# Early preparation of the weight-block differences: workers share one queue of jobs, and the borrowed activation slots are handed back through a claim

A Trainium2 kernel in Tile, reviewed for correctness before it was run.

## The reference

~~~python
import jax, jax.numpy as jnp
from jax import lax
import numpy as np
D_MODEL = 2048
BATCH = 1
SEQ = 256
DEPTH = 2
N_MIXERS = 2
N_LAYERS_A = (DEPTH + N_MIXERS - 1) // N_MIXERS
N_LAYERS_B = DEPTH // N_MIXERS
CHUNK = 64
EPS = 1e-6
A_HEADS = 8
A_DV = D_MODEL // A_HEADS
A_DK = A_DV // 2
A_QK = A_HEADS * A_DK
A_V = A_HEADS * A_DV
A_IN = 2 * A_QK + 2 * A_V + 4 * A_HEADS
B_EXPAND = 128
B_HEADS = D_MODEL // B_EXPAND
B_DK = B_EXPAND
B_DV = D_MODEL // B_HEADS
B_F = B_HEADS * B_DK
B_V = B_HEADS * B_DV
B_IN = 3 * B_F + 2 * B_V
D_FF = 5504
CONV_W = 3
kernel_name = "hybrid_mlstm_hgrn2_convglu_encoder"
def rmsnorm(x, g):
    xf = x.astype(jnp.float32)
    xf = xf * lax.rsqrt(jnp.mean(xf * xf, axis=-1, keepdims=True) + EPS)
    return xf.astype(x.dtype) * g
def head_rmsnorm(y, g, n_heads):
    b, s, w = y.shape
    yf = y.astype(jnp.float32).reshape(b, s, n_heads, w // n_heads)
    yf = yf * lax.rsqrt(jnp.mean(yf * yf, axis=-1, keepdims=True) + EPS)
    return yf.reshape(b, s, w).astype(y.dtype) * g
def to_chunks(t):
    b, s = t.shape[0], t.shape[1]
    t = t.reshape((b, s // CHUNK, CHUNK) + t.shape[2:])
    perm = (1, 0, 3, 2) + tuple(range(4, t.ndim))
    return t.transpose(perm)
def from_chunks(t):
    nc, b, h, l, d = t.shape
    return t.transpose(1, 0, 3, 2, 4).reshape(b, nc * l, h, d)
def _mlstm_chunk(carry, xs):
    c_st, n_st, m_st = carry
    q, k, v, ig, lf = xs
    L = q.shape[2]
    b = jnp.cumsum(lf, axis=-1)
    g_tot = b[..., -1]
    lower = jnp.tril(jnp.ones((L, L), dtype=bool))
    d = jnp.where(lower, b[..., :, None] - b[..., None, :] + ig[..., None, :], -jnp.inf)
    m_inter = b + m_st[..., None]
    m_t = jnp.maximum(jnp.max(d, axis=-1), m_inter)
    s = jnp.einsum('bhtk,bhsk->bhts', q, k) * jnp.exp(d - m_t[..., None])
    w_inter = jnp.exp(m_inter - m_t)
    num = jnp.einsum('bhts,bhsv->bhtv', s, v) + w_inter[..., None] * jnp.einsum('bhtk,bhvk->bhtv', q, c_st)
    den = jnp.sum(s, axis=-1) + w_inter * jnp.einsum('bhtk,bhk->bht', q, n_st)
    h = num / jnp.maximum(jnp.abs(den), jnp.exp(-m_t))[..., None]
    a = g_tot[..., None] - b + ig
    m_new = jnp.maximum(g_tot + m_st, jnp.max(a, axis=-1))
    w_s = jnp.exp(a - m_new[..., None])
    decay = jnp.exp(g_tot + m_st - m_new)
    c_st = decay[..., None, None] * c_st + jnp.einsum('bhs,bhsv,bhsk->bhvk', w_s, v, k)
    n_st = decay[..., None] * n_st + jnp.einsum('bhs,bhsk->bhk', w_s, k)
    return (c_st, n_st, m_new), h
def mlstm_direction(q, k, v, ig, lf):
    b, _, h, dk = q.shape
    dv = v.shape[-1]
    init = (jnp.zeros((b, h, dv, dk), jnp.float32), jnp.zeros((b, h, dk), jnp.float32),
            jnp.zeros((b, h), jnp.float32))
    xs = (to_chunks(q), to_chunks(k), to_chunks(v), to_chunks(ig), to_chunks(lf))
    _, out = lax.scan(_mlstm_chunk, init, xs)
    return from_chunks(out)
def mlstm_mixer(hn, w_in, b_gate, head_g, w_out):
    b, s, _ = hn.shape
    p = hn @ w_in
    q, k, v, o, gates = jnp.split(p, [A_QK, 2 * A_QK, 2 * A_QK + A_V, 2 * A_QK + 2 * A_V], axis=-1)
    gates = (gates + b_gate).astype(jnp.float32).reshape(b, s, 4, A_HEADS)
    ig_f, lf_f = gates[:, :, 0], jax.nn.log_sigmoid(gates[:, :, 1])
    ig_b, lf_b = gates[:, :, 2], jax.nn.log_sigmoid(gates[:, :, 3])
    q = q.astype(jnp.float32).reshape(b, s, A_HEADS, A_DK) * (A_DK ** -0.5)
    k = k.astype(jnp.float32).reshape(b, s, A_HEADS, A_DK)
    v = v.astype(jnp.float32).reshape(b, s, A_HEADS, A_DV)
    fl = lambda t: jnp.flip(t, axis=1)
    y = mlstm_direction(q, k, v, ig_f, lf_f) + fl(mlstm_direction(fl(q), fl(k), fl(v), fl(ig_b), fl(lf_b)))
    y = y.reshape(b, s, A_V).astype(hn.dtype)
    y = head_rmsnorm(y, head_g, A_HEADS) * jax.nn.sigmoid(o)
    return y @ w_out
def _hgrn_chunk(s_st, xs):
    q, k, lf, v = xs
    L = q.shape[2]
    b = jnp.cumsum(lf, axis=2)
    lower = jnp.tril(jnp.ones((L, L), dtype=bool))
    rel = jnp.where(lower[:, :, None], b[:, :, :, None, :] - b[:, :, None, :, :], -jnp.inf)
    attn = jnp.einsum('bhtsk,bhsk->bhts', jnp.exp(rel) * q[:, :, :, None, :], k)
    o = jnp.einsum('bhts,bhsv->bhtv', attn, v) + jnp.einsum('bhtk,bhkv->bhtv', q * jnp.exp(b), s_st)
    b_end = b[:, :, -1]
    s_st = jnp.exp(b_end)[..., None] * s_st + jnp.einsum('bhsk,bhsv->bhkv', k * jnp.exp(b_end[:, :, None] - b), v)
    return s_st, o
def hgrn_direction(q, k, lf, v):
    b, _, h, dk = q.shape
    dv = v.shape[-1]
    init = jnp.zeros((b, h, dk, dv), jnp.float32)
    _, out = lax.scan(_hgrn_chunk, init, (to_chunks(q), to_chunks(k), to_chunks(lf), to_chunks(v)))
    return from_chunks(out)
def hgrn_mixer(hn, w_in, lb, head_g, w_out):
    b, s, _ = hn.shape
    p = hn @ w_in
    q, i, g, f_f, f_b = jnp.split(p, [B_F, B_F + B_V, B_F + 2 * B_V, 2 * B_F + 2 * B_V], axis=-1)
    log_lb, log_1mlb = jnp.log(lb), jnp.log1p(-lb)
    def gate(f):
        f = f.astype(jnp.float32)
        log_f = jnp.logaddexp(log_lb, log_1mlb + jax.nn.log_sigmoid(f))
        k = (1.0 - lb) * jax.nn.sigmoid(-f)
        return (k.reshape(b, s, B_HEADS, B_DK), log_f.reshape(b, s, B_HEADS, B_DK))
    k_f, lf_f = gate(f_f)
    k_b, lf_b = gate(f_b)
    q = q.astype(jnp.float32).reshape(b, s, B_HEADS, B_DK)
    v = i.astype(jnp.float32).reshape(b, s, B_HEADS, B_DV)
    fl = lambda t: jnp.flip(t, axis=1)
    y = hgrn_direction(q, k_f, lf_f, v) + fl(hgrn_direction(fl(q), fl(k_b), fl(lf_b), fl(v)))
    y = y.reshape(b, s, B_V).astype(hn.dtype)
    y = head_rmsnorm(y, head_g, B_HEADS) * jax.nn.silu(g)
    return y @ w_out
def conv_glu(hn, w_up, conv_w, conv_b, w_down):
    u = hn @ w_up
    a, v = jnp.split(u, 2, axis=-1)
    s = a.shape[1]
    pad = CONV_W // 2
    ap = jnp.pad(a, ((0, 0), (pad, pad), (0, 0)))
    c = conv_b
    for j in range(CONV_W):
        c = c + ap[:, j:j + s] * conv_w[j]
    return (jax.nn.gelu(c, approximate=False) * v) @ w_down
def setup_inputs(seed: int = 0) -> dict:
    key = jax.random.key(seed)
    ks = jax.random.split(key, 20)
    f32 = jnp.float32
    nrm = lambda k, shape, scale: jax.random.normal(k, shape, f32) * scale
    i_bias = -3.0 + 0.1 * jax.random.normal(ks[0], (N_LAYERS_A, 2, A_HEADS), f32)
    f_bias = jnp.linspace(3.0, 6.0, A_HEADS, dtype=f32) + 0.1 * jax.random.normal(ks[1], (N_LAYERS_A, 2, A_HEADS), f32)
    b_gate = jnp.stack([i_bias[:, 0], f_bias[:, 0], i_bias[:, 1], f_bias[:, 1]], axis=1).reshape(N_LAYERS_A, 4 * A_HEADS)
    return {
        "x": jax.random.normal(ks[2], (BATCH, SEQ, D_MODEL), f32),
        "norm_mix_g": 1.0 + nrm(ks[3], (DEPTH, D_MODEL), 0.02),
        "norm_ffn_g": 1.0 + nrm(ks[4], (DEPTH, D_MODEL), 0.02),
        "mlstm_w_in": nrm(ks[5], (N_LAYERS_A, D_MODEL, A_IN), D_MODEL ** -0.5),
        "mlstm_b_gate": b_gate,
        "mlstm_head_g": 1.0 + nrm(ks[6], (N_LAYERS_A, A_V), 0.02),
        "mlstm_w_out": nrm(ks[7], (N_LAYERS_A, A_V, D_MODEL), A_V ** -0.5),
        "hgrn_w_in": nrm(ks[8], (N_LAYERS_B, D_MODEL, B_IN), D_MODEL ** -0.5),
        "hgrn_lb": nrm(ks[9], (DEPTH, B_F), 0.5),
        "hgrn_head_g": 1.0 + nrm(ks[10], (N_LAYERS_B, B_V), 0.02),
        "hgrn_w_out": nrm(ks[11], (N_LAYERS_B, B_V, D_MODEL), B_V ** -0.5),
        "ffn_w_up": nrm(ks[12], (DEPTH, D_MODEL, 2 * D_FF), D_MODEL ** -0.5),
        "ffn_conv_w": nrm(ks[13], (DEPTH, CONV_W, D_FF), CONV_W ** -0.5),
        "ffn_conv_b": nrm(ks[14], (DEPTH, D_FF), 0.02),
        "ffn_w_down": nrm(ks[15], (DEPTH, D_FF, D_MODEL), D_FF ** -0.5),
        "final_g": 1.0 + nrm(ks[16], (D_MODEL,), 0.02),
    }
def reference(x, norm_mix_g, norm_ffn_g, mlstm_w_in, mlstm_b_gate, mlstm_head_g, mlstm_w_out,
              hgrn_w_in, hgrn_lb, hgrn_head_g, hgrn_w_out, ffn_w_up, ffn_conv_w, ffn_conv_b,
              ffn_w_down, final_g):
    sm = jax.nn.softmax(hgrn_lb.astype(jnp.float32), axis=0)
    lower_bounds = jnp.cumsum(sm, axis=0) - sm[0]
    h = x
    for layer in range(DEPTH):
        j = layer // N_MIXERS
        hn = rmsnorm(h, norm_mix_g[layer])
        if layer % N_MIXERS == 0:
            mix = mlstm_mixer(hn, mlstm_w_in[j], mlstm_b_gate[j], mlstm_head_g[j], mlstm_w_out[j])
        else:
            mix = hgrn_mixer(hn, hgrn_w_in[j], lower_bounds[layer], hgrn_head_g[j], hgrn_w_out[j])
        h = h + mix
        h = h + conv_glu(rmsnorm(h, norm_ffn_g[layer]), ffn_w_up[layer], ffn_conv_w[layer],
                         ffn_conv_b[layer], ffn_w_down[layer])
    return rmsnorm(h, final_g)
_drawn_inputs = setup_inputs
def setup_inputs(seed=0):
    import zlib
    import numpy as np
    out = dict(_drawn_inputs(seed))
    spreads = {}
    factors = {'mlstm_head_g': 3.77,
     'hgrn_head_g': 21.318,
     'ffn_conv_b': 3.556,
     'final_g': 8.444,
     'norm_ffn_g': 3.522}
    for name, (base, spread) in spreads.items():
        noise = np.random.default_rng([zlib.crc32(name.encode()), seed]).standard_normal(out[name].shape)
        drawn = base * np.exp(spread * noise) if base else spread * noise
        out[name] = __import__('jax').numpy.asarray(drawn.astype(out[name].dtype))
    for name, factor in factors.items():
        out[name] = (out[name] * factor).astype(out[name].dtype)
    return out
~~~

## The kernel before

This version passed the check below.

Parts that the change does not touch are left out, as marked.

~~~python
from contextlib import ExitStack
import numpy as np
import concourse.bass as bass
import concourse.tile as tile
from concourse import mybir
F32 = mybir.dt.float32
F32R = mybir.dt.float32r
I32 = mybir.dt.int32
AF = mybir.ActivationFunctionType
ALU = mybir.AluOpType
PSUM = bass.MemoryType.PSUM
P = 128
T = 256
D = 2048
KT = D // P
FT = 5504 // P
FA = 22
FB = FT - FA
AH = 8
BH = 16
EPS = 1e-6
QSCALE = 128 ** -0.5
BIG = 1.0e4
NEG = -3.0e38
_COLS = [
# ... lines 26 to 32 left out
NPP = _n
STEP = 1.9
SPREAD = 2.4
LOOK = 3
RAW = 3
WB = 4
MORE = 2
MIX = 5
LEAD = 48
TEMP = 3
GATES = 4 * AH
SEVEN = (1, 2, 3, 4, 6, 7, 8, 9), (1, 2, 3, 4, 5, 6, 7)
EARLY = 4
END = 3
SCRATCH = 4096
SEVEN_MIX = (2, 4, 6)
QUAD = 32
TMS = (0, 4, 8, 11, 15, 18, 21)
LEVELS = (1, 2, 4, 8, 16, 32, 64)
FINE = 5
C_ID, C_MF, C_MB, C_SUM, C_LV = 0, 128, 384, 640, 768
NCST = C_LV + FINE * QUAD
def trunk_kernel(ctx, tc, xT, x_d, fg_d, pp_d, cst_d, w_gate, w_first, w_aq, w_ak, w_av, w_ao, w_aout, w_ao2,
# ... lines 56 to 58 left out
    keep = ctx.enter_context(tc.tile_pool(name="keep", bufs=1))
    wpool = ctx.enter_context(tc.tile_pool(name="wpool", bufs=1))
    ev = ctx.enter_context(tc.tile_pool(name="ev", bufs=1))
    psm = ctx.enter_context(tc.tile_pool(name="psm", bufs=4, space=PSUM))
    psa = ctx.enter_context(tc.tile_pool(name="psa", bufs=4, space=PSUM))
    pp = keep.tile([P, NPP], F32, name="pp")
    cst = keep.tile([P, NCST], F32, name="cst")
    ones = keep.tile([P, T], F32, name="ones")
    pad = keep.tile([P, 8], F32, name="pad")
    hmx = keep.tile([P, 2], F32, name="mhalf")
    hm = keep.tile([P, 2, D], F32, name="hm")
# ... lines 70 to 73 left out
    def aux(name):
        return psa.tile([P, 512], F32, tag="aux", name=name)
# ... lines 76 to 98 left out
    class Chunk:
        def __init__(self, kind, src, nk, x, done, before=None, last=False, swap=(), first=False, paced=False):
            self.last, self.swap, self.first, self.paced = last, swap, first, paced
            self.kind, self.src, self.nk, self.x, self.done, self.before = kind, src, nk, x, done, before
# ... lines 103 to 105 left out
    def load_raw(src, b0, b1, start=nc.sync.dma_start):
        raw = wpool.tile([P, 2048], F32, tag="raw", bufs=RAW, name="raw")
        start(raw[:, :b1 - b0], src[:, b0:b1])
        return raw
    def split_weights(chunks):
        def parts(r, m, pin=lambda ins: ins, more=None):
            where, bufs = wpool, WB
            if more is not None:
                turns["w"] += 1
                if turns["w"] % 3 == 0:
                    where, bufs = more, MORE
            wh, wl = (where.tile([P, 1024], F32R, tag=n, bufs=bufs, name=n) for n in ("wh", "wl"))
            pin(act.copy(wh[:, :m], r))
            pin(dve.tensor_tensor(wl[:, :m], r, wh[:, :m].bitcast(F32), ALU.subtract))
            return wh, wl
        first, loaded = chunks[0], []
        raws = first.load(loaded, chunks[1])
        for k in range(KT):
            if k == 0:
                first.x(0, pin)
            wh, wl = parts(raws[k], 512, pin)
            if k:
                first.x(k, pin)
            yield wh, wl, 1
        for ch in chunks[1:]:
            if ch.kind == "st":
                yield from split_squares(ch, parts)
                continue
            total = ch.nk * ch.width
            for b0 in range(0, total, 2048):
                b1 = min(total, b0 + 2048)
                raw = loaded.pop(0) if loaded else load_raw(ch.src, b0, b1, late if ch.paced else nc.sync.dma_start)
                for c0 in range(0, b1 - b0, 1024):
                    m = min(1024, b1 - b0 - c0)
                    at = b0 + c0 if ch is chunks[1] else total
                    if at == 0:
                        first.gate()
                    if at < LOOK * 1024:
                        wh, wl = parts(raw[:, c0:c0 + m], m, pin)
                    elif ch is chunks[2] and b0 == c0 == 0:
                        wh, wl = parts(raw[:, c0:c0 + m], m, first.behind_v)
                    else:
                        wh, wl = parts(raw[:, c0:c0 + m], m)
                    if at == (LOOK - 1) * 1024:
                        first.sums()
                    yield wh, wl, m // ch.width
    def temporary(pool_, name):
        ff = pool_.name == "ff"
        return pool_.tile([P, 1536], F32, tag="avc" if ff else name, bufs=TEMP if ff else 2, name=name)
    def split_squares(ch, parts):
        units, raws, kept = (ch.nk + 1) // 2, {}, {}
        side.until(lambda: all(ch.waits))
        def raw(u):
            if u not in raws and u < units:
                n = 1536 if u in ch.stored else min(2048, 1024 * ch.nk - 2048 * u)
                raws[u] = load_raw(ch.src, 2048 * u, 2048 * u + n)
# ... lines 162 to 173 left out
        for u in range(units):
            r = raw(u)
            yield *parts(r[:, 0:1024], 1024, more=ch.pool), 1
            if u + 1 in ch.seven and u + 1 not in ch.stored:
                combine(u + 1)
            if u in ch.seven:
# ... lines 180 to 184 left out
    def banks():
        return [psm.tile([P, 512], F32, tag="mm", name="mm") for _ in range(2)]
    def squares_by_seven(ch, fetch, ready):
# ... lines 188 to 191 left out
        def product(ps, x, w, stop):
            (xh, xl), (wh, wl) = x, w
            for i, (a, b) in enumerate(((xh, wh), (xh, wl), (xl, wh))):
                pe.matmul(ps, a, b, start=id(ps) not in begun, stop=stop and i == 2)
                begun.add(id(ps))
        def half(x, t):
# ... lines 198 to 200 left out
        def ending(u0):
            while len(ready) < ch.nk - 2 * u0:
                fetch()
            for t in range(2):
                c, left = (C11, C12, C21, C22)[2 * t:2 * t + 2], iter(ready)
                for k in range(2 * u0, ch.nk, 2):
                    p = next(left)[:2]
                    x0, end = half(ch.x(k), t), k + 2 >= ch.nk
                    product(c[0], x0, block(p, 0), end)
                    if k + 1 == ch.nk:
                        product(c[1], x0, block(p, 1), end)
                        break
                    q, x1 = next(left)[:2], half(ch.x(k + 1), t)
                    product(c[1], x1, block(p, 1), False)
                    product(c[0], x1, block(q, 0), end)
# ... lines 216 to 218 left out
        for u in range(units):
            if ch.last and u == units - END:
                ending(u)
                held.pop()
# ... lines 223 to 234 left out
            def products(*them):
                for ps, x, w in them:
                    product(ps, x, w, u == last and ps in psm_)
                    side.tick(0.65)
            def piece():
# ... lines 240 to 264 left out
    def stream(chunks):
        pieces = split_weights(chunks)
        ready = []
        def fetch():
            p = next(pieces, None)
            if p is not None:
                ready.append(p)
        for _ in range(LOOK):
            fetch()
        for ch in chunks:
# ... lines 275 to 280 left out
            k = 0
            while k < ch.nk:
                fetch()
                wh, wl, n = ready.pop(0)
# ... lines 285 to 301 left out
                for kk in range(n):
# ... lines 303 to 305 left out
                    ops = [(t, i) for t in range(2) for i in range(3)]
                    if ch.first and st:
                        ops.sort(key=lambda o: (0, 2, 1)[o[1]])
                    for t, i in ops:
                        a, w = ((0, wh), (0, wl), (T, wh))[i]
                        pe.matmul(ps[t], x[:, a + t * P:a + (t + 1) * P], w[:, c], start=st and i == 0, stop=sp and i == 2)
                    side.tick(1.3)
                    k += 1
            ch.done(ps)
    def split(dst, src, gcol, pin=lambda ins: ins):
        pin(act.activation(dst[:, 0:T], src, AF.Copy, scale=gcol))
        pin(dve.scalar_tensor_tensor(dst[:, T:2 * T], src, gcol, dst[:, 0:T].bitcast(F32), ALU.mult, ALU.subtract))
    def fm_sum(mp, ps, dst):
        b = mp.tile([P, T], F32, tag="b", bufs=3, name="b")
# ... lines 320 to 329 left out
    class Norm:
# ... lines 331 to 333 left out
        def take(self, k, src, g=None, *pin):
            self.xs[k] = keep.tile([P, 2 * T], F32R, tag=f"xt{k}", name=f"xt{k}")
            split(self.xs[k], src, col(self.g, self.o + k) if g is None else g, *pin)
        def squares(self, c, pin=lambda ins: ins):
            if c == 0:
                self.ss = ev.tile([P, 2, 4], F32, tag="ss8", bufs=2, name="ss8")
            cs = slice(512 * c, 512 * c + 512)
            for t in range(2):
                square(hm[:, t, cs], self.ss[:, t, c:c + 1], pin)
        def total(self, pin=lambda ins: ins):
            ss = self.ss
            pin(dve.tensor_tensor(ss[:, :, 0:2], ss[:, :, 0:2], ss[:, :, 2:4], ALU.add))
# ... lines 346 to 349 left out
        def turn(self, c):
            yield 2.5
            while held and not held[-1].rest:
                yield 1.0
            for k0 in (4 * c, 4 * c + 2):
                pz = psm.tile([P, 512], F32, tag="mm", name="pz") if held else aux("pz")
# ... lines 356 to 366 left out
        def finish(self):
            sums = [self.ss[:, t, 0:1] for t in range(2)]
            rc = ev.tile([P, 2], F32, tag="rc", bufs=2, name="rc")
# ... lines 370 to 373 left out
        def spread(self):
            dg = ev.tile([P, T], F32, tag="dg", bufs=1, name="dg")
            for t in range(2):
                dve.tensor_scalar(dg[:, t * P:(t + 1) * P], ident, self.rc_[:, t:t + 1], None, ALU.mult)
            pr = aux("pr")
            for t in range(2):
                pe.matmul(pr[:, t * P:(t + 1) * P], ones[:, 0:P], dg[:, t * P:(t + 1) * P], start=True, stop=True)
            self.R_ = ev.tile([P, T], F32, tag="R", bufs=2, name="R")
            act.copy(self.R_, pr[:, 0:T])
        @property
        def R(self):
            side.until(lambda: self.R_ is not None)
            return self.R_
        @property
        def rc(self):
            side.until(lambda: self.rc_ is not None)
            return self.rc_
        def x(self, k):
            side.until(lambda: self.xs[k] is not None)
            return self.xs[k]
    class FinalNorm:
        def begin(self, mp):
            small = mp.tile([P, 64], F32, name="fss")
            self.ss = small[:, 0:8].rearrange("p (a b) -> p a b", a=2)
            self.rc = small[:, 8:10]
        def load(self):
            self.g = [keep.tile([P, 512], F32, tag=f"xt{c}", name=f"fg{c}") for c in range(4)]
# ... lines 401 to 417 left out
        def half(self, ps, t):
# ... lines 419 to 424 left out
            last = keep.tile([P, 512], F32, tag=f"xt{4 + t}", name="fl")
# ... lines 426 to 435 left out
    def square(src, total, pin=lambda ins: ins):
        jk = ev.tile([P, 512], F32, tag="jk", bufs=1, name="jk")
        pin(act.activation(jk, src, AF.Square, accum_out=total))
    def head_scale(ss, width):
        rs = ev.tile([P, 2], F32, tag="rs", bufs=6, name="rs")
# ... lines 441 to 443 left out
    def project(wsrc, nk, x, norm):
        def done(c):
            def f_(ps):
                for t in range(2):
                    h = hm[:, t, 512 * c:512 * c + 512]
                    dve.tensor_tensor(h, h, ps[t], ALU.add)
                if norm is not None:
                    norm.add(c)
            return f_
        return [Chunk("tm", wsrc(c), nk, x, done(c)) for c in range(4)]
    def slot(j, name, more=None):
        where = keep if j < KT else more
        return where.tile([P, 2 * T], F32R, tag=f"yt{j}", name=f"{name}{j}")
    def token_sums(mp, i, a, b, S, last=None):
        m = 384 if last else 512
        sx = mp.tile([P, 2 * m], F32R, tag=f"sx{i}", name="sx")
# ... lines 460 to 468 left out
    def pair(src, nk, c0, x, sums, norm, seven):
# ... lines 470 to 472 left out
        def mid(ps):
            P1, P6, P7, P5 = ps
            u = ev.tile([P, 512], F32, tag="jk", bufs=1, name="u")
# ... lines 476 to 484 left out
        def done(ps):
            for c in range(2):
                for t in range(2):
                    h = part(t, c)
                    dve.tensor_tensor(h, h, ps[2 * t + c], ALU.add)
                if norm is not None and c == 0:
                    norm.add(c0)
            if norm is not None:
                side.push(second())
        def second():
# ... lines 495 to 500 left out
    def subtract(blocks, pause):
        B11, B22, B21, B12 = blocks
        for x, y, out in ((B12, B22, B22), (B12, B11, B12), (B11, B22, B11), (B21, B11, B21)):
            while turns["busy"]:
                yield 0.6
            dve.tensor_tensor(out, x, y, ALU.subtract)
            yield pause
    def prepare(tiles, todo, first, period, finished):
        loaded = []
        def load(i):
            if i < len(todo):
                r = tiles(i)
                for j in range(2):
                    late(r[j], todo[i][0][:, j * 1024:(j + 1) * 1024])
                loaded.append(r)
        yield first
        load(0)
        for i, (_, dst) in enumerate(todo):
            yield period / 2
            load(i + 1)
            yield from subtract([loaded[i][j // 2][:, j % 2 * 512:(j % 2 + 1) * 512] for j in range(4)], period / 24)
            for j in range(2):
                nc.sync.dma_start(dst[:, j * 1024:(j + 1) * 1024], loaded[i][j])
            yield period / 3
        finished.append(True)
    early = ([], []), ([], [])
    def prepare_early(layer, places):
        todo, finished = early[layer]
        left, running = list(todo), [True] * len(places)
        assert sum(n for _, n, _, _ in places) == len(todo)
        def one(place, n, first, period):
            yield first
            for _ in range(n):
                src, dst = left.pop(0)
                r = [place(j) for j in range(4)]
                for j in range(4):
                    late(r[j], src[:, j * 512:(j + 1) * 512])
                yield period * 0.45
                yield from subtract(r, 0.6)
                yield period * 0.3
                for j in range(4):
                    nc.sync.dma_start(dst[:, j * 512:(j + 1) * 512], r[j])
                yield period * 0.25 - 2.4
            running.pop()
            if not running:
                finished.append(True)
        for p in places:
            side.push(one(*p))
    def in_pool(mp):
        return lambda j: mp.tile([P, 512], F32, tag=f"p{j}", name="praw")
    def in_slots(k):
        return lambda j: keep.tile([P, 512], F32, tag=f"yt{k + j}", name="praw")
    def store(ch, src, u, todo):
        ch.stored[u] = tscr[turns["t"]]
        turns["t"] += 1
        todo.append((src[:, 2048 * u:2048 * (u + 1)], ch.stored[u]))
    def mixed(w, w2, x, norm, close, layer=None):
        c0, _, _, c3 = project(lambda c: w[c // 3], KT, x, norm)
        op, SX, first = ExitStack(), {}, c0.done
        def sums(u):
            side.until(lambda: u in SX)
            return SX[u]
        two = pair(w2, KT, 1, x, sums, norm, SEVEN_MIX)
        if layer is not None:
            for u in SEVEN_MIX:
                store(two, w2, u, early[layer][0])
# ... lines 567 to 575 left out
        def done(ps):
            side.drain()
            close()
            two.pool = op.enter_context(tc.tile_pool(name="op", bufs=1))
            two.pool.tile([P, LEAD], F32, name="lead")
            first(ps)
            side.push(token())
        c0.done, c3.before = done, op.close
        return [c0, two, c3]
    def mlstm(norm, nxt):
        YT = [None] * KT
        H = 64
        stack, startup = ExitStack(), ExitStack()
        sp = startup.enter_context(tc.tile_pool(name="sp", bufs=1))
        gx = sp.tile([P, KT + KT * T], F32, name="gx")
        wg = sp.tile([P, KT * GATES], F32, name="wg")
# ... lines 592 to 594 left out
        def load(loaded, follower):
            raws = [keep.tile([P, 512], F32, tag=f"yt{k}", name=f"raw{k}") for k in range(KT)]
# ... lines 597 to 609 left out
            for b in (0, 2048):
                r = wpool.tile([P, 2048], F32, tag="raw", bufs=RAW, name="raw")
# ... lines 612 to 620 left out
        def first_x(k, pin=None):
            if pin is not None:
                norm.take(k, hx[:, k], gx[:, k:k + 1], pin)
            return norm.xs[k]
        def begin():
            c = stack.enter_context(tc.tile_pool(name="cols", bufs=1))
            box["cc"] = c.tile([P, 2, H], F32, name="cc")
            box["emn"] = c.tile([P, 2, H], F32, name="emn")
            mp = box["mp"] = stack.enter_context(tc.tile_pool(name="ml", bufs=1))
            box["V"] = [mp.tile([P, 2, 2, 258], F32R, name=name) for name in ("Vh", "Vl")]
# ... lines 631 to 633 left out
        def gates(gs):
            with tc.tile_pool(name="gt", bufs=1) as gp:
                R = norm.R
                gz = gp.tile([P, T], F32, name="gz")
# ... lines 638 to 641 left out
                xf = gp.tile([H, T], F32, tag="xf", name="xf")
                e = gp.tile([H, T], F32, name="e")
                u = gp.tile([H, T], F32, tag="u", name="u")
                l = gp.tile([H, T], F32, tag="l", name="l")
                lf = gp.tile([H, T], F32, name="lf")
# ... lines 647 to 656 left out
                B = gp.tile([H, T], F32, tag="l", name="B")
# ... lines 658 to 664 left out
                C = gp.tile([H, T + 2], F32, name="C")
                M = gp.tile([H, T + 2], F32, tag="u", name="M")
                m = gp.tile([H, T], F32, tag="xf", name="m")
# ... lines 668 to 688 left out
        def two_parts(ps, name, scale=None):
            z = box["mp"].tile([P, T], F32, tag="qk", bufs=2, name="qk")
            zs = box["mp"].tile([P, 2 * T], F32R, tag=name, bufs=2, name=name)
# ... lines 692 to 695 left out
        def weights(hd):
            mp, cc = box["mp"], box["cc"]
            Mb = mp.tile([P, 2, T], F32, tag="Mb", bufs=2, name="Mb")
            for dr in range(2):
                r = dr * 32 + hd
                pool.dma_start(Mb[:, dr], mscr[r:r + 1].broadcast_to([P, T]))
            W = mp.tile([P, 768], F32, tag="W", bufs=2, name="W")
            for lo, hi, s, dr, t0, mk in segs:
                cs = cc[:, s, dr * 32 + hd:dr * 32 + hd + 1]
                dve.scalar_tensor_tensor(W[:, lo:hi], Mb[:, dr, t0:t0 + hi - lo], cs, mk, ALU.subtract, ALU.max)
            act.activation(W, W, AF.Exp, scale=-1.0)
            return W
        def head(st, j):
            mp, emn = box["mp"], box["emn"]
            hd = 2 * st["pr"] + j
            turns["busy"] += 1
            q, k, V, W = st["q"][j], st["k"][j], st["V"], st["W"][j]
            S = aux("S")
# ... lines 714 to 718 left out
            Wh = mp.tile([P, 768], F32R, tag="Wh", bufs=2, name="Wh")
            Wl = mp.tile([P, 768], F32R, tag="Wl", bufs=2, name="Wl")
# ... lines 721 to 723 left out
            y = mp.tile([P, 2, T], F32, tag="y", bufs=2, name="y")
            for t, dr, terms in ((0, 0, ((0, 0),)), (0, 1, ((384, 0), (512, 1))),
# ... lines 726 to 728 left out
                for i, (w, v) in enumerate(parts):
                    pe.matmul(pn[:, 0:258], w, v, start=(i == 0), stop=(i == len(parts) - 1))
                rd = mp.tile([P, 1], F32, tag="rd", bufs=4, name="rd")
                act.activation(rd, pn[:, 256:257], AF.Abs)
                dve.tensor_tensor(rd, rd, emn[:, t, dr * 32 + hd:dr * 32 + hd + 1], ALU.max)
                dve.reciprocal(rd, rd)
                if dr == 0:
# ... lines 736 to 738 left out
                yield 1.3
            ss = mp.tile([P, 2], F32, tag="ss", bufs=2, name="ss")
            for t in range(2):
                jk = ev.tile([P, 512], F32, tag="jk", bufs=1, name="jk")
                act.activation(jk[:, 0:T], y[:, t], AF.Square, accum_out=ss[:, t:t + 1])
            st["y"][j] = (y, head_scale(ss, 256))
            turns["busy"] -= 1
        def finish(st):
            for j in range(2):
                while st["y"][j] is None:
                    yield
                y, rs = st["y"][j]
                turns["busy"] += 1
                pz = aux("pz")
                for t in range(2):
                    dve.scalar_tensor_tensor(y[:, t], y[:, t], rs[:, t:t + 1], st["sg"][:, t, j * T:(j + 1) * T],
                                             ALU.mult, ALU.mult)
                yield
                for t in range(2):
                    for v in range(2):
                        pe.transpose(pz[:, v * T + t * P:v * T + (t + 1) * P], y[:, t, v * P:(v + 1) * P], ident)
                for v in range(2):
                    i = 2 * (2 * st["pr"] + j) + v
                    YT[i] = slot(i, "ya")
                    split(YT[i], pz[:, v * T:(v + 1) * T], col("a_head_g", i))
# ... lines 764 to 766 left out
        for pr in range(AH // 2):
            st = dict(pr=pr, y=[None, None], W=[None, None])
            def done_v(ps, pin=lambda ins: ins, st=st):
                Vh, Vl = box["V"]
                for t in range(2):
# ... lines 772 to 776 left out
            def done_q(ps, st=st):
                st["q"] = [two_parts(ps[j], "q", QSCALE) for j in range(2)]
                for j in range(2):
                    st["W"][j] = weights(2 * st["pr"] + j)
            def done_k(ps, st=st):
                st["k"] = [two_parts(ps[j], "k") for j in range(2)]
                for j in range(2):
                    side.push(head(st, j))
            def done_o(ps, st=st):
                sg = box["mp"].tile([P, 2, 512], F32, tag="sg", bufs=1, name="sg")
# ... lines 787 to 796 left out
            def done_first(ps, done_v=done_v):
                pq = aux("pq")
                for k in range(KT):
                    o = k % 4 * GATES
                    pin(pe.matmul(pq[o:o + GATES, 0:T], gw[:, k], hx[:, k], start=k < 4, stop=k >= KT - 4))
                gs = ev.tile([P, T], F32, tag="gs", name="gs")
                act.copy(gs, pq[:, 0:T])
                startup.close()
                begin()
                norm.finish()
                done_v(ps, note)
                side.push(start(gs))
                prepare_early(0, ((in_slots(12), 5, 40.0, 40.0), (in_slots(8), 3, 45.0, 48.0),
                                  (in_pool(box["mp"]), 4, 58.0, 52.0)))
            last = {}
            def note(ins):
                last[ins.ins.engine] = ins.ins.name
                return pin(ins)
            def behind_v(ins):
                tc.add_manual_dep(ins.ins, last[ins.ins.engine],
                                  mybir.DependencyInfo(mybir.DependencyClass.NoSync, mybir.DependencyReason.DATA),
                                  reason="order")
                return ins
            def start(gs):
                yield 6.0
                norm.spread()
                yield 1.0
                gates(gs)
            if pr == 0:
                chunks.append(Chunk("tm", w_first, KT, first_x, done_first, first=True))
                chunks[0].load, chunks[0].gate, chunks[0].sums, chunks[0].behind_v = load, gate, sums, behind_v
            else:
                chunks.append(Chunk("tm", w_av[pr - 1], KT, norm.x, done_v, paced=True))
            chunks.append(Chunk("fm", w_aq[pr], KT, norm.x, done_q, swap=((), (2,), (1,), (2,))[pr], paced=pr > 0))
            chunks.append(Chunk("fm", w_ak[pr], KT, norm.x, done_k, paced=pr > 0))
            chunks.append(Chunk("tm", w_ao[pr], KT, norm.x, done_o, paced=pr > 0))
        def yx(k):
            side.until(lambda: YT[k] is not None)
            return YT[k]
        return chunks + mixed(w_aout, w_ao2, yx, nxt, stack.close)
    def hgrn(norm, nxt):
        YT = [None] * KT
        stack = ExitStack()
        box = {}
        def begin():
            mp = box["mp"] = stack.enter_context(tc.tile_pool(name="hg", bufs=1))
            late(cst[:, C_LV:], cst_d[:, C_LV:])
            prepare_early(1, ((in_pool(mp), 9, 30.0, 44.0), (in_slots(8), 6, 45.0, 50.0), (in_slots(4), 3, 60.0, 52.0)))
            box["turn"] = 0
            lb = box["lb"] = mp.tile([P, KT], F32, name="lb")
            oml = box["oml"] = mp.tile([P, KT], F32, name="oml")
            t0 = mp.tile([P, 2, KT], F32, name="t0")
            t1 = mp.tile([P, KT], F32, name="t1")
            raw = pp[:, OFF["lb"]:OFF["lb"] + 2 * KT].rearrange("p (a b) -> p a b", a=2)
            dve.tensor_tensor(t1, raw[:, 0], raw[:, 1], ALU.max)
            for i in range(2):
                dve.tensor_tensor(t0[:, i], raw[:, i], t1, ALU.subtract)
            act.activation(t0, t0, AF.Exp)
            dve.tensor_tensor(t1, t0[:, 0], t0[:, 1], ALU.add)
            dve.reciprocal(t1, t1)
# ... lines 857 to 865 left out
        def take(hd, what, ps):
            mp = box["mp"]
            st = heads[hd]
            if what == 0:
                st["q"] = mp.tile([P, T], F32, tag="q", bufs=2, name="q")
                fm_scaled(mp, ps, norm.R, st["q"], box["oml"][:, hd:hd + 1])
                st["QK"] = mp.tile([P, 1280], F32, tag="QK", bufs=2, name="QK")
                st["G"] = mp.tile([P, 768], F32, tag="G0", bufs=2, name="G")
# ... lines 874 to 876 left out
            KZ, QZ, G = st["QK"][:, 0:512], st["QK"][:, 640:1152], st["G"]
            z = mp.tile([P, T], F32, tag="z", bufs=2, name="z")
# ... lines 879 to 882 left out
            act.activation(kz, z, AF.Sigmoid, scale=-1.0)
            act.activation(g, g, AF.Identity, bias=lb[:, hd:hd + 1], scale=oml[:, hd:hd + 1])
            pool.tensor_tensor(QZ[:, (1 - dr) * T:(2 - dr) * T], st["q"], g, ALU.mult)
            if dr == 0:
                pool.tensor_copy(G[:, 512:768], g)
            else:
                st["ks"] = mp.tile([P, T], F32, tag="ks", bufs=2, name="ks")
                pool.tensor_tensor(st["ks"], KZ[:, 0:T], KZ[:, T:2 * T], ALU.add)
                side.push(head(hd))
        def head(hd):
            mp = box["mp"]
            st = heads[hd]
            while hd and "done" not in heads[hd - 1]:
                yield 0.3
            QK = st["QK"]
            KZ, QZ = QK[:, 0:640], QK[:, 640:1280]
            q, ks, G = st["q"], st["ks"], st["G"]
            AT = mp.tile([P, 4, P], F32, tag="AT", bufs=2, name="AT")
            AD = mp.tile([P, 2, QUAD], F32, tag="AD", bufs=2, name="AD")
            def gather(h):
                i = box["turn"] % (4 + MIX)
                box["turn"] += 1
                if i < 4:
                    m = keep.tile([P, 2, T], F32, tag=f"yt{KT - 4 + i}", name=f"kq{i}")
                else:
                    m = mp.tile([P, 2, T], F32, tag="kq", bufs=MIX, name="kq")
# ... lines 909 to 915 left out
            def both(ps):
                return ps.rearrange("p (a b) -> p a b", a=2)
            step = SPREAD if hd < BH - 2 else STEP
            mask = [cst[:, C_LV + i * QUAD:C_LV + (i + 1) * QUAD].bitcast(I32).unsqueeze(1).broadcast_to([P, 2, QUAD])
                    for i in range(FINE)]
            ms, n = [gather(1)], T
            yield step
            for li, h in enumerate(LEVELS):
# ... lines 924 to 926 left out
                if h < 64:
                    ms.append(gather(2 * h))
                    n //= 2
                    G2 = mp.tile([P, 3 * n], F32, tag=f"G{h}", bufs=2, name="G2")
                    pool.tensor_tensor(G2, G[:, 0:6 * n:2], G[:, 1:6 * n:2], ALU.mult)
                    G = G2
# ... lines 933 to 937 left out
            pe.matmul(pa[:, 3 * P:4 * P], KZ[:, T + P:2 * T], QZ[:, 0:P], start=True, stop=True)
            product(pa[:, 0:T], *ms[6], 64, lambda b: (b // 2 ^ 1) * 64)
            product(pa[:, 0:T], *ms[5], QUAD, lambda b: (b ^ 1) * QUAD)
            product(pa[:, 0:T], ks, q, QUAD, lambda b: b * QUAD)
            for i in reversed(range(FINE)):
                product(pd[:, i * 64:(i + 1) * 64], *ms[i], QUAD, lambda b: b * QUAD)
            for j in range(4):
                o = slice(j * QUAD, (j + 1) * QUAD)
# ... lines 946 to 952 left out
            yield
            while "V" not in st["qd"]:
                yield
            V, j = st["qd"]["V"], hd % 4
            py = aux("py")
            y = mp.tile([P, T], F32, tag="y", bufs=4, name="y")
            ss = mp.tile([P, 2], F32, tag="ss", bufs=2, name="ss")
# ... lines 960 to 964 left out
            for t in range(2):
                jk = ev.tile([P, 512], F32, tag="jk", bufs=1, name="jk")
                act.activation(jk[:, 0:P], y[:, t * P:(t + 1) * P], AF.Square, accum_out=ss[:, t:t + 1])
            st["y"] = (y, head_scale(ss, 128))
        def finish(qd, four):
            for j in range(4):
                hd = 4 * qd + j
                while "y" not in heads[hd]:
                    yield
                y, rs = heads[hd]["y"]
                for t in range(2):
                    c = slice(t * P, (t + 1) * P)
                    dve.scalar_tensor_tensor(y[:, c], y[:, c], rs[:, t:t + 1], four["sg"][:, t, j * P:(j + 1) * P],
                                             ALU.mult, ALU.mult)
                yield
                pz = aux("pz")
                for t in range(2):
                    c = slice(t * P, (t + 1) * P)
                    pe.transpose(pz[:, c], y[:, c], ident)
                YT[hd] = slot(hd, "yb")
                split(YT[hd], pz[:, 0:T], col("b_head_g", hd))
        heads = [dict() for _ in range(BH)]
        chunks, vs, gs, fs = [], [], [], []
        for qd in range(BH // 4):
            four = dict()
            def done_v(ps, four=four):
                four["V"] = box["mp"].tile([P, 2, 512], F32, tag="V", bufs=1, name="V")
                for t in range(2):
                    act.activation(four["V"][:, t], ps[t], AF.Copy, scale=norm.rc[:, t:t + 1])
            def done_g(ps, four=four, qd=qd):
                sg = four["sg"] = box["mp"].tile([P, 2, 512], F32, tag="sg", bufs=1, name="sg")
                for t in range(2):
# ... lines 997 to 1016 left out
        def yx(k):
            side.until(lambda: YT[k] is not None)
            return YT[k]
        return chunks + mixed(w_bout, w_bo2, yx, nxt, stack.close, 1)
    def ffn(layer, norm, nxt):
# ... lines 1022 to 1025 left out
        def begin():
            box["mp"] = stack.enter_context(tc.tile_pool(name="ff", bufs=1))
            box["mp"].tile([P, LEAD], F32, name="lead")
# ... lines 1029 to 1032 left out
        def done_up(f, i, GT, SX, seven):
            def go(ps):
# ... lines 1035 to 1051 left out
                GT.append(g)
                if i % 2 and i // 2 in seven:
                    n = seven.index(i // 2)
                    z = GT[i - 1][:, P:T], GT[i - 1][:, T + P:2 * T]
# ... lines 1056 to 1058 left out
        for part, (f0, nf) in enumerate(((0, FA), (FA, FB))):
            GT, SX, todo, finished = [], {}, [], []
            def prep(todo=todo, finished=finished, nf=nf):
                if not pairs[0].pool:
                    begin()
                side.push(prepare(lambda i: [box["mp"].tile([P, 1024], F32, tag=("wh", "wl")[i % 2], bufs=MORE, name="praw")
                                             for _ in range(2)],
                                  todo, 18.0, (nf * 10.4 - 26.0) / len(todo), finished))
            for i in range(nf):
                chunks.append(Chunk("fm", w_up[layer, f0 + i], KT, norm.x, done_up(f0 + i, i, GT, SX, SEVEN[part]),
                                    prep if i == 0 else None,
                                    swap=(2,) if part and i == 0 else (3,) if f0 + i == 1 else (), paced=True))
            def two(src, c0, norm, seven, first=0, todo=todo, finished=finished, GT=GT, SX=SX, nf=nf):
                ch = pair(src, nf, c0, lambda k: GT[k], lambda u: SX[u], norm, seven)
                ch.waits = [finished]
                for i, u in enumerate(seven):
                    store(ch, src, u, early[layer][0] if i < first else todo)
                if first:
                    ch.waits = [early[layer][1]] + [finished] * (first < len(seven))
                pairs.append(ch)
                return ch
            w0, w1 = w_d0[layer][:, f0 * 1024:(f0 + nf) * 1024], w_d3[layer] if part else w_d1[layer]
            chunks.append(two(w0, 0, nxt if part else None, SEVEN[part], 0 if part else len(SEVEN[0])))
            chunks.append(two(w1, 2, nxt if part and not ending else None, SEVEN[part],
                              0 if not part else len(SEVEN[1]) if ending else EARLY))
            if part:
                chunks[-1].last = ending
# ... lines 1086 to 1114 left out
def _cols(w, width):
    K, N = w.shape
# ... lines 1117 to 1133 left out
def layout(x, norm_mix_g, norm_ffn_g, mlstm_w_in, mlstm_b_gate, mlstm_head_g, mlstm_w_out, hgrn_w_in, hgrn_lb,
           hgrn_head_g, hgrn_w_out, ffn_w_up, ffn_conv_w, ffn_conv_b, ffn_w_down, final_g):
    A = np.asarray
# ... lines 1137 to 1141 left out
    def squares(v):
        m = len(v) // 2
        w = v[:2 * m].reshape(m, 2, P, 2, 512)
        w = np.stack([w[:, 0, :, 0], w[:, 1, :, 1], w[:, 1, :, 0], w[:, 0, :, 1]], axis=2)
# ... lines 1146 to 1173 left out
def build(nc, ins, out_shape=(2, P, D), **kw):
    ap = {k: nc.dram_tensor("in_" + k, a.shape, mybir.dt.from_np(a.dtype), kind="ExternalInput").ap()
          for k, a in ins.items()}
    out = nc.dram_tensor("out", out_shape, F32, kind="ExternalOutput").ap()
    mscr = nc.dram_tensor("mscr", (64, T), F32, kind="Internal").ap()
    tscr = nc.dram_tensor("tscr", (len(SEVEN_MIX) + 4 * len(SEVEN[0]) + 4 * len(SEVEN[1]), P, 2048), F32, kind="Internal").ap()
# ... lines 1180 to 1185 left out
def kernel(**inputs):
    import concourse.bacc as bacc
    from concourse.bass_utils import run_bass_kernel_spmd
    ins = layout(**inputs)
    nc = bacc.Bacc("TRN2", target_bir_lowering=False, num_devices=1, dynamic_dma_scratch_size=SCRATCH)
# ... lines 1191 to 1195 left out
~~~

## The change

While a mixer layer runs, background workers load weight blocks, form four block differences on the VectorE and store them to DRAM scratch for the later seven-product matmuls. The change replaces the fixed job count per worker: each worker takes the next job from the shared queue while jobs remain and its place is still open. Workers that borrow the `yt` slots stop once the mixer needs them. `claim` closes a group of four slots and waits for a job in flight there to store its result, and the worker in the mixer's own pool finishes whatever is left.

~~~diff
--- before.py
+++ after.py
@@ -523,34 +523,40 @@
                 nc.sync.dma_start(dst[:, j * 1024:(j + 1) * 1024], loaded[i][j])
             yield period / 3
         finished.append(True)
     early = ([], []), ([], [])
+    lent, closed = set(), set()
     def prepare_early(layer, places):
         todo, finished = early[layer]
         left, running = list(todo), [True] * len(places)
-        assert sum(n for _, n, _, _ in places) == len(todo)
-        def one(place, n, first, period):
+        closed.clear()
+        def one(k, place, first, period):
             yield first
-            for _ in range(n):
+            while left and k not in closed:
+                lent.add(k)
                 src, dst = left.pop(0)
                 r = [place(j) for j in range(4)]
                 for j in range(4):
                     late(r[j], src[:, j * 512:(j + 1) * 512])
-                yield period * 0.45
+                yield period * 0.6
                 yield from subtract(r, 0.6)
-                yield period * 0.3
                 for j in range(4):
                     nc.sync.dma_start(dst[:, j * 512:(j + 1) * 512], r[j])
-                yield period * 0.25 - 2.4
+                lent.discard(k)
+                yield period * 0.4 - 2.4
             running.pop()
             if not running:
                 finished.append(True)
         for p in places:
             side.push(one(*p))
-    def in_pool(mp):
-        return lambda j: mp.tile([P, 512], F32, tag=f"p{j}", name="praw")
-    def in_slots(k):
-        return lambda j: keep.tile([P, 512], F32, tag=f"yt{k + j}", name="praw")
+    def in_pool(mp, first, period):
+        return -1, lambda j: mp.tile([P, 512], F32, tag=f"p{j}", name="praw"), first, period
+    def in_slots(k, first, period):
+        return k // 4, lambda j: keep.tile([P, 512], F32, tag=f"yt{k + j}", name="praw"), first, period
+    def claim(j):
+        closed.add(j // 4)
+        while j // 4 in lent:
+            yield 0.6
     def store(ch, src, u, todo):
         ch.stored[u] = tscr[turns["t"]]
         turns["t"] += 1
         todo.append((src[:, 2048 * u:2048 * (u + 1)], ch.stored[u]))
@@ -747,8 +753,9 @@
             for j in range(2):
                 while st["y"][j] is None:
                     yield
                 y, rs = st["y"][j]
+                yield from claim(2 * (2 * st["pr"] + j))
                 turns["busy"] += 1
                 pz = aux("pz")
                 for t in range(2):
                     dve.scalar_tensor_tensor(y[:, t], y[:, t], rs[:, t:t + 1], st["sg"][:, t, j * T:(j + 1) * T],
@@ -805,10 +812,9 @@
                 begin()
                 norm.finish()
                 done_v(ps, note)
                 side.push(start(gs))
-                prepare_early(0, ((in_slots(12), 5, 40.0, 40.0), (in_slots(8), 3, 45.0, 48.0),
-                                  (in_pool(box["mp"]), 4, 58.0, 52.0)))
+                prepare_early(0, (in_slots(12, 40.0, 40.0), in_slots(8, 47.0, 40.0), in_pool(box["mp"], 55.0, 56.0)))
             last = {}
             def note(ins):
                 last[ins.ins.engine] = ins.ins.name
                 return pin(ins)
@@ -840,9 +846,9 @@
         box = {}
         def begin():
             mp = box["mp"] = stack.enter_context(tc.tile_pool(name="hg", bufs=1))
             late(cst[:, C_LV:], cst_d[:, C_LV:])
-            prepare_early(1, ((in_pool(mp), 9, 30.0, 44.0), (in_slots(8), 6, 45.0, 50.0), (in_slots(4), 3, 60.0, 52.0)))
+            prepare_early(1, (in_pool(mp, 30.0, 43.0), in_slots(8, 45.0, 50.0), in_slots(4, 60.0, 50.0)))
             box["turn"] = 0
             lb = box["lb"] = mp.tile([P, KT], F32, name="lb")
             oml = box["oml"] = mp.tile([P, KT], F32, name="oml")
             t0 = mp.tile([P, 2, KT], F32, name="t0")
@@ -980,8 +986,9 @@
                 pz = aux("pz")
                 for t in range(2):
                     c = slice(t * P, (t + 1) * P)
                     pe.transpose(pz[:, c], y[:, c], ident)
+                yield from claim(hd)
                 YT[hd] = slot(hd, "yb")
                 split(YT[hd], pz[:, 0:T], col("b_head_g", hd))
         heads = [dict() for _ in range(BH)]
         chunks, vs, gs, fs = [], [], [], []
~~~

## The check

The check is the build for the chip, then a run in the instruction-level simulator with its race detector on. The run must end, and the outputs must be finite and agree with the reference within bounds. The ways it can end:

A. it passes
B. a data race: two accesses to the same memory (SBUF, PSUM or DRAM) that nothing orders, a PSUM bank conflict among them
C. a semaphore race: a wait that different increments can meet, or an increment or clear that is not ordered with a wait and can change what the wait sees
D. deadlock or hang: instructions wait on each other for ever, whether the build finds the cycle, the simulator stops, or the run times out
E. NaN or inf turns up in an output or on the way
F. wrong values: finite, but they differ from the reference by more than the check allows
G. a read of memory that was never written or still holds another tile's data, or an access out of bounds
H. the build refuses the kernel: no space, an operand or instruction that the hardware rules do not allow, or a check of the builder such as low-precision accumulation
I. the chip stops the program with an error

## The review, before the run

**Python level.** `return k // 4, lambda j: ..., first, period` is a four-tuple, because a lambda body ends at the comma. It matches `one(k, place, first, period)`. Slots 12, 8 and 4 become groups 3, 2 and 1; the pool is -1.

**All jobs done.** There is no yield between `while left and k not in closed` and `left.pop(0)`, so no job is taken twice. `claim` never adds -1 to `closed`, so the pool worker leaves only when `left` is empty. `finished` is appended after the last worker ends. The queue holds 8 + 4 = 12 jobs in layer 0 and 3 + 8 + 7 = 18 in layer 1, the sums the removed assert enforced. `split_squares` waits on `finished` through `all(ch.waits)`, and `side.drain()` runs before `close()` frees the pool holding `p0..p3`.

**Slot ownership.** In the mLSTM, head `hd` writes slots `2*hd` and `2*hd+1`, and one claim of `2*hd` covers both since they share a group. In HGRN the claim is `hd`. `closed.add` precedes the wait, so a worker cannot lend again. The load, subtract and store of `praw` are therefore all traced before the `ya`/`yb` tile of that tag is first written. Tile holds that write until the store has read the old tile. `closed.clear()` runs at each layer's start, after the previous layer was drained.

**Generator cycle, mLSTM.** The worker's `subtract` waits for `turns["busy"]` to be zero. `finish` claims before `turns["busy"] += 1`, so it is not busy while it waits. Heads never wait on `finish`, so busy falls to zero.

**Slot cycle, mLSTM.** This is the place that deserves the least trust. `y` has two buffers. If `finish` of pair 2 were held past the heads of pair 3, four of their `pn` tiles could fill the four `aux` banks waiting for a `y` slot. The transposes that free `y` need a later `aux` tile, so that would be a true cycle.

Take about 20.8 ticks for a token-major chunk and 10.4 for a feature-major one, which makes 62.4 per pair. `finish(2)` then starts near 166 and the heads of pair 3 near 208. Group 2 loads near 47, 87 and 127, and its third store is near 162 after the busy wait. Even a load at 166 is subtracted near 190 and stored near 193. The claim is released before 208. Group 3 may be lent near 214 and hold `finish(3)` until about 240, but no head comes after it.

**Slot cycle, HGRN.** Here the claim follows the transposes, so one `pz` bank is held across yields. `y` is already read by then, three of the four `aux` banks remain, and the subtract and store need no PSUM. No `busy` increment is visible in HGRN. The wait is at most 0.6 × 50 + 2.4, about 33 ticks, against roughly 104 per quad. `y` with four buffers covers a quad, and `sg` of the next quad comes later. `gather` uses `yt12..15`, which no worker borrows in that layer; heads and `finish(3)` keep their pace.

**Stores.** The store now follows the subtract at once. Tile orders DVE → DMA and the reuse of the slot, and also write-then-read of `tscr`, as before. The DMA page of the Trainium skill says queue order alone does not order dependent DMAs; these edges rest on completion semaphores from Tile, and the change adds no manual one.

**Space, layout, numerics.** Tags, shapes and pools are unchanged. The same four subtractions run on the same blocks; only the place of a job differs. The destination travels with its source in `todo`, so sharing cannot swap results. All four quarters are loaded before they are read.

Chances: A 83, B 2, C 1, D 9, E 0.5, F 1.5, G 1.5, H 1, I 0.5.

Forecast: A

## The result

The version passed the check.

## An earlier try

An earlier version of this change deadlocked:

~~~text
DeadlockException: Deadlock detected!
Tile praw_2674 (needed by I-2678, InstDMACopy from kernel.py::329) is waiting for a slot of tag 'yt8' of pool 'keep' (bufs=1); all of that tag's slots are held by ya8_2555.
If the tiles on a line above must be live at the same time, raise bufs= for their tag or give some of them another tag.
  line 1191, in kernel: build(nc, ins)
  line 1180, in build: with tile.TileContext(nc, schedule_with_timeline_sim=True) as tc:
~~~

From that version to this one:

~~~diff
--- before.py
+++ after.py
@@ -518,44 +518,50 @@
         for i, (_, dst) in enumerate(todo):
             yield period / 2
             load(i + 1)
             yield from subtract([loaded[i][j // 2][:, j % 2 * 512:(j % 2 + 1) * 512] for j in range(4)], period / 24)
             for j in range(2):
                 nc.sync.dma_start(dst[:, j * 1024:(j + 1) * 1024], loaded[i][j])
             yield period / 3
         finished.append(True)
     early = ([], []), ([], [])
+    lent, closed = set(), set()
     def prepare_early(layer, places):
         todo, finished = early[layer]
         left, running = list(todo), [True] * len(places)
-        assert sum(n for _, n, _, _ in places) == len(todo)
-        def one(place, n, first, period):
+        closed.clear()
+        def one(k, place, first, period):
             yield first
-            for _ in range(n):
+            while left and k not in closed:
+                lent.add(k)
                 src, dst = left.pop(0)
                 r = [place(j) for j in range(4)]
                 for j in range(4):
                     late(r[j], src[:, j * 512:(j + 1) * 512])
-                yield period * 0.45
+                yield period * 0.6
                 yield from subtract(r, 0.6)
-                yield period * 0.3
                 for j in range(4):
-                    late(dst[:, j * 512:(j + 1) * 512], r[j])
-                yield period * 0.25 - 2.4
+                    nc.sync.dma_start(dst[:, j * 512:(j + 1) * 512], r[j])
+                lent.discard(k)
+                yield period * 0.4 - 2.4
             running.pop()
             if not running:
                 finished.append(True)
         for p in places:
             side.push(one(*p))
-    def in_pool(mp):
-        return lambda j: mp.tile([P, 512], F32, tag=f"p{j}", name="praw")
-    def in_slots(k):
-        return lambda j: keep.tile([P, 512], F32, tag=f"yt{k + j}", name="praw")
+    def in_pool(mp, first, period):
+        return -1, lambda j: mp.tile([P, 512], F32, tag=f"p{j}", name="praw"), first, period
+    def in_slots(k, first, period):
+        return k // 4, lambda j: keep.tile([P, 512], F32, tag=f"yt{k + j}", name="praw"), first, period
+    def claim(j):
+        closed.add(j // 4)
+        while j // 4 in lent:
+            yield 0.6
     def store(ch, src, u, todo):
         ch.stored[u] = tscr[turns["t"]]
         turns["t"] += 1
         todo.append((src[:, 2048 * u:2048 * (u + 1)], ch.stored[u]))
     def mixed(w, w2, x, norm, close, layer=None):
         c0, _, _, c3 = project(lambda c: w[c // 3], KT, x, norm)
         op, SX, first = ExitStack(), {}, c0.done
         def sums(u):
             side.until(lambda: u in SX)
@@ -742,18 +748,19 @@
                 jk = ev.tile([P, 512], F32, tag="jk", bufs=1, name="jk")
                 act.activation(jk[:, 0:T], y[:, t], AF.Square, accum_out=ss[:, t:t + 1])
             st["y"][j] = (y, head_scale(ss, 256))
             turns["busy"] -= 1
         def finish(st):
             for j in range(2):
                 while st["y"][j] is None:
                     yield
                 y, rs = st["y"][j]
+                yield from claim(2 * (2 * st["pr"] + j))
                 turns["busy"] += 1
                 pz = aux("pz")
                 for t in range(2):
                     dve.scalar_tensor_tensor(y[:, t], y[:, t], rs[:, t:t + 1], st["sg"][:, t, j * T:(j + 1) * T],
                                              ALU.mult, ALU.mult)
                 yield
                 for t in range(2):
                     for v in range(2):
                         pe.transpose(pz[:, v * T + t * P:v * T + (t + 1) * P], y[:, t, v * P:(v + 1) * P], ident)
@@ -800,20 +807,19 @@
                     o = k % 4 * GATES
                     pin(pe.matmul(pq[o:o + GATES, 0:T], gw[:, k], hx[:, k], start=k < 4, stop=k >= KT - 4))
                 gs = ev.tile([P, T], F32, tag="gs", name="gs")
                 act.copy(gs, pq[:, 0:T])
                 startup.close()
                 begin()
                 norm.finish()
                 done_v(ps, note)
                 side.push(start(gs))
-                prepare_early(0, ((in_slots(12), 5, 40.0, 40.0), (in_slots(8), 4, 47.0, 40.0),
-                                  (in_pool(box["mp"]), 3, 55.0, 56.0)))
+                prepare_early(0, (in_slots(12, 40.0, 40.0), in_slots(8, 47.0, 40.0), in_pool(box["mp"], 55.0, 56.0)))
             last = {}
             def note(ins):
                 last[ins.ins.engine] = ins.ins.name
                 return pin(ins)
             def behind_v(ins):
                 tc.add_manual_dep(ins.ins, last[ins.ins.engine],
                                   mybir.DependencyInfo(mybir.DependencyClass.NoSync, mybir.DependencyReason.DATA),
                                   reason="order")
                 return ins
@@ -835,19 +841,19 @@
             return YT[k]
         return chunks + mixed(w_aout, w_ao2, yx, nxt, stack.close)
     def hgrn(norm, nxt):
         YT = [None] * KT
         stack = ExitStack()
         box = {}
         def begin():
             mp = box["mp"] = stack.enter_context(tc.tile_pool(name="hg", bufs=1))
             late(cst[:, C_LV:], cst_d[:, C_LV:])
-            prepare_early(1, ((in_pool(mp), 9, 30.0, 43.0), (in_slots(8), 6, 45.0, 50.0), (in_slots(4), 3, 60.0, 50.0)))
+            prepare_early(1, (in_pool(mp, 30.0, 43.0), in_slots(8, 45.0, 50.0), in_slots(4, 60.0, 50.0)))
             box["turn"] = 0
             lb = box["lb"] = mp.tile([P, KT], F32, name="lb")
             oml = box["oml"] = mp.tile([P, KT], F32, name="oml")
             t0 = mp.tile([P, 2, KT], F32, name="t0")
             t1 = mp.tile([P, KT], F32, name="t1")
             raw = pp[:, OFF["lb"]:OFF["lb"] + 2 * KT].rearrange("p (a b) -> p a b", a=2)
             dve.tensor_tensor(t1, raw[:, 0], raw[:, 1], ALU.max)
             for i in range(2):
                 dve.tensor_tensor(t0[:, i], raw[:, i], t1, ALU.subtract)
@@ -975,18 +981,19 @@
                 for t in range(2):
                     c = slice(t * P, (t + 1) * P)
                     dve.scalar_tensor_tensor(y[:, c], y[:, c], rs[:, t:t + 1], four["sg"][:, t, j * P:(j + 1) * P],
                                              ALU.mult, ALU.mult)
                 yield
                 pz = aux("pz")
                 for t in range(2):
                     c = slice(t * P, (t + 1) * P)
                     pe.transpose(pz[:, c], y[:, c], ident)
+                yield from claim(hd)
                 YT[hd] = slot(hd, "yb")
                 split(YT[hd], pz[:, 0:T], col("b_head_g", hd))
         heads = [dict() for _ in range(BH)]
         chunks, vs, gs, fs = [], [], [], []
         for qd in range(BH // 4):
             four = dict()
             def done_v(ps, four=four):
                 four["V"] = box["mp"].tile([P, 2, 512], F32, tag="V", bufs=1, name="V")
                 for t in range(2):
~~~

## Why

The slots `yt8`..`yt11` belong to pool `keep` with one buffer per tag. Two of the kinds of tile that use them matter here: the workers' `praw` tiles and the mixer's `ya`/`yb` tiles. A `praw` tile is short-lived: load, `subtract`, store. A `ya` tile lives until the output projection has read it through `yx`. Within one mixer layer, the design relies on every `praw` of a tag coming before the `ya` or `yb` of that tag in code order.

The earlier try shows the other order. There the worker on slots 8..11 had four jobs by fixed count, `(in_slots(8), 4, 47.0, 40.0)`. Tile `ya8` is the first that `finish` makes for `pr` = 2, since `i = 2 * (2 * st["pr"] + j) + v` gives 8 at `j` = 0, `v` = 0. The message has `ya8_2555` as holder and `praw_2674`, a later tile of tag `yt8`, as waiter. So in code order `ya8` came first, a worker trip started after it, and the projection that reads `ya8` came later still. The load waited for `ya8` to be released, and that release needs those later reads. Which link leads from the blocked load back to the reads is not printed.

The count was a guess about time. The trips start at nominal ticks 47, 87, 127 and 167, plus any waiting in `subtract`. The version before the change used three jobs at 45, 93 and 141, and passed. Nothing in the earlier try tied the last trip to the moment when `finish` reached the slots.

Now the order is stated in code. `claim` runs `closed.add(j // 4)` first, and the worker tests `while left and k not in closed:` with no yield before `lent.add(k)` and the tile calls. After a claim no new `praw` can appear in that group until the next `closed.clear()`. The second half, `while j // 4 in lent`, holds `finish` until `lent.discard(k)`, which follows the four stores. So the whole life of a lent tile is traced before `YT[i] = slot(i, "ya")`.

Small slips that could break this or its sharing of jobs (not run):

- A claim after `turns["busy"] += 1` in the mLSTM `finish`: the worker sits in `while turns["busy"]`, `finish` sits in `claim`, and neither generator moves again if a job of that group still has a subtract to issue.
- `lent.discard(k)` before `subtract`: `ya` could be traced between a load and its subtract, leaving `praw` accesses behind a newer tile of the slot.
- A `claim` that could close key -1: the pool worker might leave with jobs in `left`, and `finished` would be set for blocks of `tscr` never written. As written, `j // 4` is never negative, so the pool worker leaves only when `left` is empty. That is why the assert could go.
- No `closed.clear()`: layer 1 would find groups 1 and 2 closed, and the pool worker would do all 18 jobs, which costs time but skips no job.

In HGRN the claim stands after the transposes, so `pz` is held while it waits. After the transposes the release of `pz` needs `split`, which needs the `yt` slot, which needs the worker's store. None of these needs a new `aux` tile, so the printed code shows no cycle here, provided `split` can be scheduled ahead of work that waits for a bank.

The evidence does not isolate the claim. The earlier try also stored through `late` instead of `nc.sync.dma_start` and used other delays. No run shown has the new loop over the queue without the claim. The tick arithmetic rests partly on omitted lines.

## On a chip

The blocks go out to `tscr` by four DMAs a job and come back later by others; the Trainium skill's page "DMA: Bandwidth & Descriptors" says that sharing a queue does not order such a pair, so on a chip it rests on the completion semaphores that Tile generates. Nothing shown tells whether the worker periods suit a chip's real timing; by the code, a mismatch with that timing should cost a built kernel time rather than correctness, because the order is fixed when the kernel is built. Other periods give another order, which the build has to check again.

## The review in hindsight

The review was right, and the deciding step is "`closed.add` precedes the wait, so a worker cannot lend again." That is the guard against the order seen in the earlier try, where a `praw` tile of `yt8` came after `ya8`. The review also caught that `finish` claims before raising `busy`, which keeps the two generators from waiting on each other.

Two arguments were weaker than they read. For HGRN it said "three of the four `aux` banks remain", but the wait it allowed is about 33 ticks, and other heads can take further `aux` tiles in that time; it did not count them. The firmer argument is that the read which frees `pz` depends on no later `aux` tile.

The mLSTM slot cycle was closed with estimated ticks, such as "The claim is released before 208". Those figures are the kind of guess that the earlier try's fixed count rested on, and they show likelihood rather than order. The review did mark this as the place that "deserves the least trust"; it could have added that it was left to the run.

## What to carry to other kernels

When background work borrows single-buffer slots from tiles that live long, check that every borrowed tile comes, in code order, before the long-lived one or after its last use. A job count tuned to expected timing does not ensure that: one job too late left a load waiting for a slot held by `ya8`, and the build found a deadlock. In a hand-over, check that it first bars new borrowing, then waits for the borrower in flight, and does so before raising any flag that the borrower itself waits on; check also what the waiter holds meanwhile. When a fixed count is replaced by a queue, check that some worker can never be shut out, and that completion is announced after every job is done.
